# A change to a kernel

A Trainium2 kernel in Tile. Each change is traced through the code before it is run; then its result is given, and at the end why.

## The inputs

From the reference program:

~~~python
D_MODEL = 1024
BATCH = 1
SEQ = 4096
DEPTH = 1
CHUNK = 64
Q_BLOCK = 128
D_MIX = D_MODEL
W_ATTN = D_MIX // 2
W_RWKV = D_MIX - W_ATTN
ATTN_HEAD_DIM = 64
ATTN_HEADS = W_ATTN // (2 * ATTN_HEAD_DIM)
RWKV_HEAD_DIM = 64
RWKV_HEADS = W_RWKV // RWKV_HEAD_DIM
DECAY_LORA = max(32, int(round(1.8 * D_MODEL ** 0.5 / 32)) * 32)
AAA_LORA = max(32, int(round(1.8 * D_MODEL ** 0.5 / 32)) * 32)
RMS_EPS = 1e-6
SUBLN_EPS = 1e-5
GN_EPS = 1e-5 * RWKV_HEAD_DIM
SPLITS = (W_ATTN, W_ATTN, W_ATTN, W_ATTN,
          W_RWKV, W_RWKV, W_RWKV, DECAY_LORA, AAA_LORA, W_RWKV)
D_IN = sum(SPLITS)
SHIFT_WIDTH = 3 * W_RWKV + DECAY_LORA + AAA_LORA
kernel_name = "hymba_diffattn_rwkv7_chunk_causal"
_first_inputs = setup_inputs
_narrow_inputs = setup_inputs
~~~

The reference program's inputs, by name, type and shape:

~~~text
x: float32 [1, 4096, 1024]
norm_g: float32 [1, 1024]
w_in: float32 [1, 1024, 4224]
lambda_q1: float32 [1, 64]
lambda_k1: float32 [1, 64]
lambda_q2: float32 [1, 64]
lambda_k2: float32 [1, 64]
subln_g: float32 [1, 128]
shift_mu: float32 [1, 1664]
w0: float32 [1, 512]
w2: float32 [1, 64, 512]
a0: float32 [1, 512]
a2: float32 [1, 64, 512]
k_k: float32 [1, 512]
k_a: float32 [1, 512]
r_k: float32 [1, 8, 64]
ln_x_g: float32 [1, 512]
ln_x_b: float32 [1, 512]
w_out: float32 [1, 1024, 1024]
final_g: float32 [1024]
~~~

## The kernel

This version passes the check below. Parts that the changes do not touch are left out, as marked.

~~~python
import math
from contextlib import ExitStack
import concourse.bass as bass
import concourse.tile as tile
from concourse import mybir
from concourse.masks import make_identity
from concourse._compat import with_exitstack
F32 = mybir.dt.float32
F32R = mybir.dt.float32r
I32 = mybir.dt.int32
AF = mybir.ActivationFunctionType
ALU = mybir.AluOpType
AX = mybir.AxisListType
PSUM = bass.MemoryType.PSUM
DRAM = bass.MemoryType.DRAM
C_Q, C_K, C_V, C_GA, C_R, C_KB, C_VB, C_WA, C_GB = 0, 512, 1024, 1536, 2048, 2560, 3072, 3584, 3712
LAM_INIT = 0.8 - 0.6 * math.exp(-0.3 * 0)
NEG_HALF_E = -0.5 * math.exp(-0.5)
RMS_EPS = 1e-6
SUBLN_EPS = 1e-5
# ... lines 21 to 32 stand in the diff
def rr(ap):
    return ap.bitcast(F32R)
@with_exitstack
def hymba_kernel(
    ctx: ExitStack,
    tc: tile.TileContext,
    x, norm_g, w_in, lambda_q1, lambda_k1, lambda_q2, lambda_k2, subln_g, shift_mu,
    w0, w2, a0, a2, k_k, k_a, r_k, ln_x_g, ln_x_b, w_out, final_g,
    out,
    phases=(1, 2, 3),
    scratch=None,
):
    nc = tc.nc
    S, D = x.shape[1], x.shape[2]
    KD = D // 128
    NB = S // BT
    NU = S // 256
    x, out = x[0], out[0]
    w_in, w_out = w_in[0], w_out[0]
    cst = ctx.enter_context(tc.tile_pool(name="cst", bufs=1))
    dram = ctx.enter_context(tc.tile_pool(name="dram", bufs=1, space=DRAM))
    def scr(name, shape, dt=F32):
        if scratch is not None and name in scratch:
            return scratch[name]
        return dram.tile(shape, dt, name=name)
    q_d = scr("q_d", [4, 2, 2, 64, S])
    k_d = scr("k_d", [4, 2, 2, 64, S])
    v_d = scr("v_d", [S, 512])
    ga_d = scr("ga_d", [S, 512])
    rb_d = scr("rb_d", [4, 128, S])
    kb_d = scr("kb_d", [4, 128, S])
    wa_d = scr("wa_d", [128, S])
    vb_d = scr("vb_d", [S + 1, 512])
    gb_d = scr("gb_d", [S, 512])
    mix_d = scr("mix_d", [S, D])
    ws_d = scr("ws_d", [17, 4, 128, 1024])
# ... lines 69 to 74 left out
    def rsqrt(dst, src, scale, eps):
        n = src.shape[-1]
        nc.gpsimd.tensor_scalar(dst, src, scale, eps, ALU.mult, ALU.add)
        nc.gpsimd.tensor_tensor(dst, dst, mhalf[: src.shape[0], :n], ALU.pow)
# ... lines 79 to 88 left out
def _phase1(ctx, tc, nc, e):
    x, w_in, norm_g, shift_mu = e["x"], e["w_in"], e["norm_g"], e["shift_mu"]
    S, D, KD, NB, NU = e["S"], e["D"], e["KD"], e["NB"], e["NU"]
    ident, rsqrt = e["ident"], e["rsqrt"]
    q_d, k_d, v_d, ga_d = e["q_d"], e["k_d"], e["v_d"], e["ga_d"]
    rb_d, kb_d, wa_d, vb_d, gb_d, mix_d = e["rb_d"], e["kb_d"], e["wa_d"], e["vb_d"], e["gb_d"], e["mix_d"]
    ws_d = e["ws_d"]
    NT = BT // 256
    rp = ctx.enter_context(tc.tile_pool(name="rp", bufs=1))
    rt2 = ctx.enter_context(tc.tile_pool(name="rt2", bufs=W["tb1"]))
    sml = ctx.enter_context(tc.tile_pool(name="sml", bufs=2))
    c1 = ctx.enter_context(tc.tile_pool(name="c1", bufs=1))
    xp = ctx.enter_context(tc.tile_pool(name="xp", bufs=1))
    xtp = ctx.enter_context(tc.tile_pool(name="xtp", bufs=1))
    wsp = ctx.enter_context(tc.tile_pool(name="wsp", bufs=W["wb"]))
    pop = ctx.enter_context(tc.tile_pool(name="pop", bufs=1))
    stg = ctx.enter_context(tc.tile_pool(name="stg", bufs=W["sb"]))
    ps_g = ctx.enter_context(tc.tile_pool(name="ps_g", bufs=3, space=PSUM))
    ps_c = ctx.enter_context(tc.tile_pool(name="ps_c", bufs=1, space=PSUM))
    ps_y = ctx.enter_context(tc.tile_pool(name="ps_y", bufs=1, space=PSUM))
    ps_j = ctx.enter_context(tc.tile_pool(name="ps_j", bufs=W["pj"], space=PSUM))
    def pair_cols(dst, src):
        for hf in range(2):
            nc.sync.dma_start(dst[64 * hf:64 * hf + 64], src[0, 256 * hf:256 * hf + 256].rearrange("(p f) -> f p", p=4))
    def stack_rows(dst, src):
        for hf in range(2):
            lo = 256 * (1 - hf)
            nc.sync.dma_start(dst[64 * hf:64 * hf + 64], src[:, lo:lo + 256].to_broadcast([64, 256]))
    bg = {}
    xh = xtp.tile([128, KD, BT], F32R, name="xh")
    xl = xtp.tile([128, KD, BT], F32R, name="xl")
    assert NT == 2
    xraw = {}
    def x_load(b, t):
# ... lines 123 to 129 stand in the diff
    def x_norm(b, t, junk=None):
        for xv in xraw[b, t]:
            ss = sml.tile([128, 2], F32, tag="ss", name="ss")
            for hf in range(2):
                jk = ps_g.tile([128, 512], F32, tag="pg", name="jk") if junk is None else junk
                nc.scalar.activation(jk, xv[:, 512 * hf:512 * hf + 512], AF.Square, accum_out=ss[:, hf:hf + 1])
            rs = sml.tile([128, 1], F32, tag="rs", name="rs")
            nc.vector.tensor_tensor(rs, ss[:, 0:1], ss[:, 1:2], ALU.add)
            rsqrt(rs, rs, 1.0 / D, RMS_EPS)
            nc.vector.tensor_scalar_mul(xv, xv, rs)
    def x_trans(b, t):
        xs = xraw.pop((b, t))
        ts = slice(256 * t, 256 * t + 256)
        for k2 in range(KD // 2):
            pt = ps_g.tile([128, 2, 256], F32, tag="pg", name="pt")
            for kk in range(2):
                k = 2 * k2 + kk
                for s in range(2):
                    nc.tensor.transpose(pt[:, kk, 128 * s:128 * s + 128], xs[s][:, 128 * k:128 * k + 128], ident)
            for kk in range(2):
                k = 2 * k2 + kk
# ... lines 151 to 240 stand in the diff
            nc.scalar.activation(o, po, AF.Copy, scale=om_f[:, gi:gi + 1])
            mu = mu_f[:, gi:gi + 1]
            nc.vector.scalar_tensor_tensor(o[:, 1:512], in0=po[:, 0:511], scalar=mu, in1=o[:, 1:512], op0=ALU.mult, op1=ALU.add)
            nc.vector.scalar_tensor_tensor(o[:, 0:1], in0=carry[:, gi:gi + 1], scalar=mu, in1=o[:, 0:1], op0=ALU.mult, op1=ALU.add)
            nc.vector.tensor_copy(carry[:, gi:gi + 1], po[:, 511:512])
            nc.sync.dma_start(dst[:, t0:t0 + 512], o)
        return f
    def ev_split(dst, h, t0):
        def f(po):
            a = stg.tile([128, 512], F32R, tag="st", name="sh")
            b = stg.tile([128, 512], F32R, tag="st", name="sl")
            nc.scalar.copy(a, po)
            nc.vector.tensor_tensor(b, po, fr(a), ALU.subtract)
# ... lines 254 to 321 stand in the diff
    HELD = min(NB, W["held"])
# ... lines 323 to 340 stand in the diff
    UN = {}
    cdone, odone, bvd = [0], [0], [0]
    pre = {}
    def tmp(nm):
        return rt2.tile([128, 2, 256], F32, tag="tmp", name=nm)
    def load_rk(u, hp):
        t0 = 256 * u
        p2 = slice(2 * hp, 2 * hp + 2)
        rr_, kr = tmp("rr"), tmp("kr")
        nc.sync.dma_start(rr_, rb_d[p2, :, t0:t0 + 256].rearrange("j p t -> p j t"))
        nc.sync.dma_start(kr, kb_d[p2, :, t0:t0 + 256].rearrange("j p t -> p j t"))
        return rr_, kr
    def p_load(u):
        wa = sml.tile([128, 256], F32, tag="wa", name="wa", bufs=1)
        nc.sync.dma_start(wa, wa_d[:, 256 * u:256 * u + 256])
        pre[u] = (wa, load_rk(u, 0))
    p1done, gsdone = [0], [0]
    PU = {}
    def p1_unit(u):
        while odone[0] < 2 * (u - 2) or cdone[0] < 4 * (u - 1) or gsdone[0] < u:
            yield 1
        ARF = rp.tile([128, 4, 4, 2, 64], F32, tag="ARF", name="ARF", bufs=2)
        WC = sml.tile([128, 4, 4], F32, tag="WC", name="WC", bufs=3)
        BON = sml.tile([128, 4, 4], F32, tag="BON", name="BON", bufs=3)
        RN = sml.tile([128, 4, 4], F32, tag="RN", name="RN", bufs=3)
        rnv = RN.rearrange("p (a b) j -> p a b j", b=2)
        wa, nx = pre.pop(u)
# ... lines 368 to 371 left out
        for i in range(2):
            hi, lo = slice(64 * i, 64 * i + 64), slice(64 - 64 * i, 128 - 64 * i)
            nc.scalar.copy(wah[i][hi], wa[hi])
            nc.vector.tensor_tensor(wah[i][lo], wa[hi], fr(wah[i][hi]), ALU.subtract)
        yield W["a0"]
        for hp in range(2):
            p2 = slice(2 * hp, 2 * hp + 2)
            rv, kr = nx
            pw = ps_g.tile([128, 2, 256], F32, tag="pg", name="pw")
            pa = ps_g.tile([128, 2, 256], F32, tag="pg", name="pa")
            for j in range(2):
                for i, po in enumerate((pw, pa)):
                    nc.tensor.matmul(po[:, j], lrh[i][:, 2 * hp + j], wah[i], start=True, stop=False)
                    nc.tensor.matmul(po[:, j], lrl[i][:, 2 * hp + j], wah[i], start=False, stop=True)
            q2 = tmp("q2")
# ... lines 387 to 389 left out
            lw = tmp("lw")
            tha = tmp("tha")
# ... lines 392 to 411 left out
            f = tmp("f")
# ... lines 413 to 428 left out
            nc.vector.tensor_tensor(arv[:, :, 1], v3(rv), ec[:, :, 1:65], ALU.mult)
            rk = rv
            nc.gpsimd.tensor_tensor(rk, rv, km, ALU.mult)
# ... lines 432 to 435 left out
            for hf in range(2):
                sl = slice(64 * hf, 64 * hf + 64)
                nc.vector.tensor_tensor(bkv[sl, :, 1 - hf], v3(km)[sl], v3(en)[sl], ALU.mult)
# ... lines 439 to 441 left out
            for hf in range(2):
                sl = slice(64 * hf, 64 * hf + 64)
                nc.vector.scalar_tensor_tensor(bkv[sl, :, hf], in0=v3(tha)[sl], scalar=-0.5, in1=v3(en)[sl], op0=ALU.mult, op1=ALU.mult)
# ... lines 445 to 451 left out
            yield W["ba"]
            bov = BON.rearrange("p (a b) j -> p a b j", b=2)
            for par in range(2):
                for hf in range(2):
                    nc.scalar.copy(bov[64 * hf:64 * hf + 64, :, par, p2], pbn[64 * par:64 * par + 64, :, :, 1 - hf])
            yield W["a9"]
        PU[u] = (ARF, WC, BON, RN, BKF)
    def p2_unit(u):
        while u not in PU:
            yield 1
        ARF, WC, BON, RN, BKF = PU.pop(u)
# ... lines 463 to 465 left out
        for c in range(4):
            while cdone[0] < 4 * u + c + 1 - W["gb"]:
                yield 1
            GS[c] = rp.tile([128, 4, 2, 128], F32, tag="GS", name="GS", bufs=W["gb"])
            bkt[c] = rp.tile([128, 4, 128], F32, tag="bkt", name="bkt", bufs=W["gb"])
            pgs = [ps_g.tile([128, 4, 128], F32, tag="pg", name="pgg") for _ in range(2)]
            for j in range(4):
                for h in range(2):
                    sl = slice(64 * h, 64 * h + 64)
                    nc.tensor.matmul(
                        pgs[h][:, j], BKF[sl, j, c].rearrange("p s t -> p (s t)"),
                        ARF[sl, j, c].rearrange("p s t -> p (s t)"), start=True, stop=True)
# ... lines 478 to 485 left out
            nc.scalar.copy(bkt[c], pbk)
            for q in range(4):
                sl = slice(32 * q, 32 * q + 32)
                nc.scalar.copy(DG[sl, 4 * c:4 * c + 4], GS[c][sl, :, q // 2, 32 * (q % 2):32 * (q % 2) + 32])
# ... lines 490 to 495 left out
        nc.gpsimd.iota(TL, pattern=[[1, 32], [-2, 16]], base=0, channel_multiplier=0, allow_small_or_imprecise_dtypes=True)
# ... lines 497 to 521 left out
        while cdone[0] < 4 * (u - 1):
            yield
        Zs = rp.tile([128, 16, 32], F32, tag="e2", name="Zs", bufs=3)
        nc.scalar.copy(Zs[32:64], pz[32:64])
        nc.vector.tensor_copy(Zs[96:128], pz[96:128])
        for q in range(4):
            sl = slice(32 * q, 32 * q + 32)
            nc.scalar.copy(TT[sl, :, 32 * (q % 2):32 * (q % 2) + 32], DT[sl])
        for c in range(4):
            for h in range(2):
                sl = slice(64 * h, 64 * h + 64)
                nc.gpsimd.tensor_scalar(GS[c][sl, :, h, 0:64], ARF[sl, :, c, 0], 1.0, 0.0, ALU.mult, ALU.add)
# ... lines 534 to 542 left out
        nc.scalar.copy(TT[0:32, :, 32:64], pt[0:32])
# ... lines 544 to 547 left out
    def load_v(g):
        t0 = 128 * g
        vs = rp.tile([128, 2, 256], F32, tag="vs", name="vs", bufs=2)
        vp = rp.tile([128, 2, 256], F32, tag="vp", name="vp", bufs=1)
        for hf in range(2):
            cl = slice(256 * (1 - hf), 256 * (1 - hf) + 256)
            sl = slice(64 * hf, 64 * hf + 64)
            nc.sync.dma_start(vs[sl], vb_d[t0 + 1:t0 + 129, cl].rearrange("(c p) d -> p c d", p=64))
            nc.sync.dma_start(vp[sl], vb_d[t0:t0 + 128, cl].rearrange("(c p) d -> p c d", p=64))
        return vs, vp
    def shift_v(vs, vp):
        nc.gpsimd.tensor_tensor(vp, vp, vs, ALU.subtract)
# ... lines 560 to 563 left out
    def fill_v(svu, vs, c):
        src = vs[:, c].rearrange("p (o n) -> p o n", o=1)
        lo = svu[0:64].rearrange("p (a b) j d -> p a b (j d)", b=2)[:, :, 1]
        hi = svu[64:128].rearrange("p (a b) j d -> p a b (j d)", b=2)[:, :, 0]
        nc.scalar.copy(lo, src[0:64].broadcast_to([64, 2, 256]))
        nc.vector.tensor_copy(hi, src[64:128].broadcast_to([64, 2, 256]))
    posts = []
    def c_stream():
# ... lines 572 to 575 left out
        py = None
        for ch in range(4 * NU):
            u, c = divmod(ch, 4)
            while u not in UN:
# ... lines 580 to 582 left out
                pl = ps_y.tile([128, 2, 4, 64], F32, tag="py", name="pl").rearrange("p a b c -> p (a b c)")
                nc.tensor.matmul(pl[:, 0:1], orow, lam, start=True, stop=True)
                nc.vector.tensor_copy(e["nlam"], pl[:, 0:1])
            if c % 2 == 0:
                while odone[0] < ch // 2 - 1:
                    yield
                if vnext is not None:
                    vs = vnext
                else:
                    vs, vp = load_v(ch // 2)
                    yield W["c0"]
# ... lines 594 to 600 left out
            if c % 2 == 1 and vnext is not None:
# ... lines 602 to 612 left out
            for j in range(4):
                for h in range(2):
                    sl = slice(64 * h, 64 * h + 64)
                    nc.tensor.matmul(pu[sl, j], TT[sl, 4 * c + j], xs[sl, j], start=True, stop=True)
            if c % 2 == 0:
                py = ps_y.tile([128, 2, 4, 64], F32, tag="py", name="py")
            for j in range(4):
                for h in range(2):
                    sl = slice(64 * h, 64 * h + 64)
                    ot = slice(64 * (1 - h), 64 * (1 - h) + 64)
                    nc.tensor.matmul(py[ot, c % 2, j], ARF[sl, j, c, 1], svu[sl, h, j],
                                     start=(c % 2 == 0 and j == 0), stop=False, skip_group_check=True)
# ... lines 625 to 627 left out
            if vnext is None and ch + 2 < 4 * NU and c % 2 == 0 and bvd[0] >= ch // 2 and done_r[0] * BT >= 64 * (ch + 4):
                vnext, vp = load_v(ch // 2 + 1)
            yield W["c5"]
            for h in range(2):
                sl = slice(64 * h, 64 * h + 64)
                nc.vector.tensor_tensor(svu[sl, 2 + h], pu[sl], RN[sl, c].rearrange("p (j o) -> p j o", o=1).to_broadcast([64, 4, 64]), ALU.mult)
# ... lines 634 to 637 left out
            for j in range(4):
                for h in range(2):
                    sl = slice(64 * h, 64 * h + 64)
                    ot = slice(64 * (1 - h), 64 * (1 - h) + 64)
                    nc.tensor.matmul(py[ot, c % 2, j], GS[c][:, j, h, 64:128], svu[:, 2 + h, j],
                                     start=False, stop=(c % 2 == 1 and j == 3), skip_group_check=True)
                if j == 1:
                    yield W["c7"]
            for h in range(2):
                sl = slice(64 * h, 64 * h + 64)
                nc.vector.tensor_tensor(nsv[sl, h], pst[sl], svu[sl, h], ALU.add)
            for h in range(2):
                sl = slice(64 * h, 64 * h + 64)
                nc.vector.tensor_tensor(nsv[sl, h], nsv[sl, h], WC[sl, :, c:c + 1].to_broadcast([64, 4, 64]), ALU.mult)
            if c % 2 == 1 and vnext is not None:
# ... lines 653 to 655 left out
            if c % 2 == 1:
                posts.append((ch // 2, py, vs, BON))
            cdone[0] += 1
            if c == 3:
                UN.pop(u)
    def g8(a):
        return a.rearrange("p c (j d) -> p (c j) d", d=64)
    def o_stream():
        for g in range(2 * NU):
            while not posts:
                yield
            _, py, vs, BON = posts.pop(0)
            t0, c2 = 128 * g, g % 2
            yv = pop.tile([128, 2, 256], F32, tag="yv", name="yv")
            nc.scalar.copy(yv, py.rearrange("p c j d -> p c (j d)"))
            bon = BON[:, 2 * c2:2 * c2 + 2].rearrange("p c (j o) -> p (c j) o", o=1)
            bv = pop.tile([128, 2, 256], F32, tag="bv", name="bv")
# ... lines 673 to 680 left out
            sq = pop.tile([128, 2, 256], F32, tag="sq", name="sq")
# ... lines 682 to 686 left out
            gb = pop.tile([128, 2, 256], F32, tag="sq", name="gb")
            for hf in range(2):
                cl = slice(256 * (1 - hf), 256 * (1 - hf) + 256)
                nc.sync.dma_start(gb[64 * hf:64 * hf + 64], gb_d[t0:t0 + 128, cl].rearrange("(c p) d -> p c d", p=64))
            yield W["o3"]
            yield W["o4"]
            nc.vector.tensor_tensor(g8(yv), g8(yv), vr.unsqueeze(2).broadcast_to([128, 8, 64]), ALU.mult)
            nc.vector.tensor_tensor(yv, yv, lng.unsqueeze(1).broadcast_to([128, 2, 256]), ALU.mult)
            yield W["o5"]
            nc.vector.tensor_tensor(yv, yv, bv, ALU.add)
            nc.vector.scalar_tensor_tensor(yv.rearrange("p c d -> p (c d)"), in0=yv.rearrange("p c d -> p (c d)"), scalar=0.5, in1=gb.rearrange("p c d -> p (c d)"), op0=ALU.mult, op1=ALU.mult)
            for hf in range(2):
                sl = slice(64 * hf, 64 * hf + 64)
                cl = 512 + 256 * (1 - hf)
                nc.sync.dma_start(mix_d[t0:t0 + 128, cl:cl + 256].rearrange("(c p) d -> p c d", p=64), yv[sl])
            odone[0] += 1
            yield W["o6"]
    def p1_stream():
        for u in range(NU):
            while done_r[0] * BT < 256 * (u + 1):
                yield 1
            p_load(u)
            yield W["ld"]
            yield from p1_unit(u)
    def p2_stream():
        for u in range(NU):
            yield from p2_unit(u)
    for n, (kind, b) in enumerate(order):
# ... lines 715 to 738 stand in the diff
    pair_cols(mu_f[:, 1:5], shift_mu[:, 0:512])
    pair_cols(mu_f[:, 5:9], shift_mu[:, 512:1024])
    om_f = c1.tile([128, 9], F32, name="om_f")
    nc.vector.tensor_scalar(om_f, mu_f, -1.0, 1.0, ALU.mult, ALU.add)
    carry = c1.tile([128, 9], F32, name="carry")
    nc.vector.memset(carry, 0.0)
    for _ in range(W["ms"]):
        next(mg)
    mu_v = c1.tile([128, 256], F32, name="mu_v")
    stack_rows(mu_v, shift_mu[:, 1024:1536])
    lng = c1.tile([128, 256], F32, name="lng")
    stack_rows(lng, e["ln_x_g"])
    lnb = c1.tile([128, 256], F32, name="lnb")
    stack_rows(lnb, e["ln_x_b"])
    w0h = c1.tile([128, 4], F32, name="w0h")
    pair_cols(w0h, e["w0"])
    nc.vector.tensor_scalar_mul(w0h, w0h, 0.5)
    a0h = c1.tile([128, 4], F32, name="a0h")
    pair_cols(a0h, e["a0"])
    nc.vector.tensor_scalar_mul(a0h, a0h, 0.5)
    kkg = c1.tile([128, 4], F32, name="kkg")
    pair_cols(kkg, e["k_k"])
# ... lines 761 to 767 left out
    w2a2 = tmp("w2a2").rearrange("p a (b d) -> p a b d", d=64).rearrange("p a (q h) d -> p (a q) h d", h=2)
# ... lines 769 to 774 left out
    for i in range(2):
        hi = slice(64 * i, 64 * i + 64)
        for k in range(2):
            nc.scalar.copy(lrh[i][64 * k:64 * k + 64], wlv[hi])
        for k in range(2):
            nc.vector.tensor_tensor(lrl[i][64 * k:64 * k + 64], wlv[hi], fr(lrh[i][hi]), ALU.subtract)
# ... lines 781 to 793 left out
    for hf in range(2):
        sl = gmask[64 * hf:64 * hf + 64]
        nc.gpsimd.affine_select(out=sl[:, 0], in_=sl[:, 0], pattern=[[1, 64]], compare_op=ALU.is_gt, fill=0.0, base=0, channel_multiplier=-1)
        nc.gpsimd.affine_select(out=sl[:, 1], in_=sl[:, 1], pattern=[[1, 64]], compare_op=ALU.is_ge, fill=0.0, base=0, channel_multiplier=-1)
# ... lines 798 to 801 left out
    nc.gpsimd.iota(lane, pattern=[[0, 1]], base=0, channel_multiplier=1)
# ... lines 803 to 808 left out
    nc.sync.dma_start(vb_d[0:1, :], TTs[0].rearrange("p a b -> p (a b)")[0:1, 0:512])
    lt = pop.tile([128, 512], F32, tag="yv", name="lt")
    lv = lt[0:1, 0:256].rearrange("o (i d) -> o i d", i=4)
    for i, n in enumerate(("lambda_q1", "lambda_k1", "lambda_q2", "lambda_k2")):
# ... lines 813 to 820 left out
    orow = pop.tile([128, 512], F32, tag="bv", name="orow")[0:1, 0:128]
    nc.vector.memset(orow, 1.0)
    nc.vector.tensor_tensor(lam, ls[:, 1:2], ls[:, 0:1], ALU.subtract)
    nc.vector.tensor_scalar_add(lam, lam, -LAM_INIT)
    with ExitStack():
        side = [p1_stream(), p2_stream(), c_stream(), o_stream()]
        wait = {g: 0 for g in side}
        dfl = dict(zip(side, W["df"]))
        def tick():
            for g in list(side):
# ... lines 831 to 833 left out
                try:
                    wait[g] = (next(g) or dfl[g]) - 1
                except StopIteration:
                    side.remove(g)
        for _ in mg:
            tick()
        while side:
# ... lines 841 to 844 left out
def _phase2(ctx, tc, nc, e):
    S = e["S"]
    ident, mhalf, zcol, nlam = e["ident"], e["mhalf"], e["zcol"], e["nlam"]
    q_d, k_d, v_d, ga_d, mix_d = e["q_d"], e["k_d"], e["v_d"], e["ga_d"], e["mix_d"]
    NR = S // 128
    NKB = S // 1024
    c2 = ctx.enter_context(tc.tile_pool(name="c2", bufs=1))
    qp = ctx.enter_context(tc.tile_pool(name="qp", bufs=4))
    sml = ctx.enter_context(tc.tile_pool(name="sml2", bufs=8))
# ... lines 854 to 858 left out
    kk = ctx.enter_context(tc.tile_pool(name="kk", bufs=4))
# ... lines 860 to 862 left out
    ps_o = ctx.enter_context(tc.tile_pool(name="ps_o", bufs=1, space=PSUM))
# ... lines 864 to 875 left out
    assert sorted(flat) == [(h, i) for h in range(4) for i in range(NR)]
# ... lines 877 to 879 left out
    def op(eng, cost, fn, deps=(), prio=5, lat=None):
        o = Op()
        o.eng, o.cost, o.fn, o.prio = eng, cost, fn, prio
        o.deps = [d for d in dict.fromkeys(deps) if d is not None]
        o.lat = {"PE": 290, "SP": 2200}.get(eng, 130) if lat is None else lat
# ... lines 885 to 887 left out
        for d in o.deps:
            d.outs.append(o)
        o.start = o.end = None
        ops.append(o)
        return o
    RING = 96
    XW = W["xw"]
    RT = RING // 2 * 128
# ... lines 896 to 900 left out
    def load_k(h, b):
        k = (kk if b else kk0).tile([128, 2, 1024], F32, tag="k", name="k")
# ... lines 903 to 905 left out
    def load_v(h, b):
        v = (vv if b else vv0).tile([128, 8, 128], F32, tag="v", name="v")
        nc.sync.dma_start(v, v_d[1024 * b:1024 * b + 1024, 128 * h:128 * h + 128].rearrange("(n p) d -> p n d", p=128))
        vt[h, b] = v
    def load_q(h, i2):
        ta = qp.tile([128, 2, 256], F32, tag="ta", name="ta")
        tb = qp.tile([128, 2, 256], F32, tag="tb", name="tb")
        for i in range(2):
            src = q_d[h, i].rearrange("m d t -> d m t")[:, :, 256 * i2:256 * i2 + 256]
            nc.sync.dma_start(ta[64 * i:64 * i + 64], src)
            nc.sync.dma_start(tb[64 - 64 * i:128 - 64 * i], src)
        qt[h, i2] = (ta, tb)
    class Feed:
        def __init__(self, keys_of, load, cap, cost, lead):
            self.uses, self.ops, self.prev = {}, {}, {}
            order, hist = [], {}
            for n, r in enumerate(flat):
                for k in keys_of(r):
                    if k not in self.prev:
                        c, bufs = cap(k)
                        hs = hist.setdefault(c, [])
                        self.prev[k] = hs[-bufs] if len(hs) >= bufs else None
                        hs.append(k)
                        order.append(k)
            self.load, self.cost = load, cost
        def get(self, k):
            if k not in self.ops:
                p = self.prev[k]
                self.ops[k] = op("SP", self.cost, lambda: self.load(*k), self.uses.get(p, ()))
            return self.ops[k]
        def use(self, k, o):
            self.uses.setdefault(k, []).append(o)
# ... lines 938 to 941 left out
    def spans(off, n, w):
        res, c = [], 0
        while c < n:
            x = min(n - c, w - c % w, RT - (off + c) % RT)
            res.append((c, (off + c) % (RING * 128), x))
            c += x
        return res
    owner = [None] * RING
    fins = []
    qks, ts, pvs, evs, ttrs = [], [], [], [], []
    prog = {}
    state = {}
    pos = 0
    nrow = {}
    for t, sr in enumerate(srows):
        tot = sum(i + 1 for _, i in sr)
# ... lines 958 to 962 left out
    for ri, (h, i) in enumerate(flat):
        nk = 128 * (i + 1)
        off = pos
        pos = (pos + nk) % (RING * 128)
        st = {}
        t, acc, tot = nrow[h, i]
        nw = (nk + 1023) // 1024 + 1
        gate = fins[ri - 7] if ri >= 7 else None
        ql = QF.get((h, i // 2))
        rt = []
        def a_row(st=st):
# ... lines 974 to 979 left out
            st["ss"] = sml.tile([128, 1], F32, tag="ss2", name="ss")
        qs = slice(128 * (i % 2), 128 * (i % 2) + 128)
        nmx = 0
        for b in range(i // 8 + 1):
            n = min(1024, nk - 1024 * b)
            kl = KF.get((h, b))
            slots = [((off // 128) + 8 * b + j) % RING for j in range(n // 128)]
            wdeps = [owner[x] for x in slots]
            cuts = [(c, ro, x) for c, ro, x in spans(off, nk, 1024) if 1024 * b <= c < 1024 * b + n]
            for m in range(2):
                def qk(h=h, i=i, b=b, m=m, n=n, st=st, qs=qs, first=(b == 0 and m == 0), a_row=a_row):
                    if first:
# ... lines 992 to 994 left out
                    for c in range(0, n, 512):
                        w = min(512, n - c)
                        k = kt[h, b]
                        nc.tensor.matmul(ps[:, c:c + w], rr(ta[:, m, qs]), rr(k[:, m, c:c + w]), start=True, stop=False)
                        nc.tensor.matmul(ps[:, c:c + w], rr(tb[:, m, qs]), rr(k[:, m, c:c + w]), start=False, stop=True)
                    st["ps", b, m] = ps
                q = op("PE", sum(2 * min(512, n - c) / 2.4 + 6 for c in range(0, n, 512)), qk,
                       [ql, kl, gate, ttrs[-2] if len(ttrs) >= 2 else None], lat=W["pelat"])
                prog[q] = t + (acc + 8 * b + m * n / 256) / tot
                qks.append(q)
                KF.use((h, b), q)
                QF.use((h, i // 2), q)
                for ci, (c, ro, x) in enumerate(cuts):
# ... lines 1008 to 1014 left out
                    rt.append(tt)
                ttrs.append(tt)
            nmx += len(cuts)
        def f_nm(st=st, n=nmx):
            nc.vector.tensor_reduce(st["nm"], st["mx"][:, :, :n], AX.X, ALU.max, negate=True)
        nm = op("DVE", 75, f_nm, rt, prio=0)
        ex, le = [], 0
        for c, ro, x in spans(off, nk, XW if ri < len(flat) - W["xn"] else W["xl"]):
            for m in range(2):
                def f_ex(m=m, ro=ro, x=x, st=st, j=le):
                    nc.scalar.activation(rg(m, ro, x), rg(m, ro, x), AF.Exp, bias=st["nm"][:, m:m + 1],
                                         accum_out=st["lp"][:, m, j:j + 1])
                ex.append(op("ACT", 0.833 * x + 280, f_ex, [nm], prio=5))
            le += 1
        def f_ls(st=st, n=le):
            nc.vector.tensor_reduce(st["ls"], st["lp"][:, :, :n], AX.X, ALU.add)
        def f_rl(st=st):
            nc.vector.reciprocal(st["rl"], st["ls"])
        def f_rho(st=st):
# ... lines 1034 to 1039 left out
        for c, ro, x in spans(off, nk, W["cw"]):
# ... lines 1041 to 1044 left out
            cb.append((c, x, op("DVE", x / 0.96 + 130, f_cb, [rho], prio=2)))
        ng = (i + 4) // 4
        pv = None
        for g in range(ng):
            n = min(4, i + 1 - 4 * g)
            def f_t(g=g, n=n, off=off, st=st):
                tp = ps_t.tile([128, 4, 128], F32, tag="tp", name="tp")
                for j in range(n):
                    c = (off + 512 * g + 128 * j) % (RING * 128)
                    nc.tensor.transpose(tp[:, j], rg(0, c, 128), ident)
                st["tp", g] = tp
            tq = op("PE", 110 * n, f_t,
                    [y for c, x, y in cb if c < 512 * g + 128 * n and c + x > 512 * g] + [evs[-W["tb"]] if len(evs) >= W["tb"] else None],
                    lat=W["pelat"])
            prog[tq] = t + W["lag2"] + (acc + 4 * g) / tot
            ts.append(tq)
            for j in range(n):
                owner[((off // 128) + 4 * g + j) % RING] = tq
            def f_ev(g=g, n=n, st=st):
                pt = pp.tile([128, 4, 128], F32, tag="pt", name="pt", bufs=W["pb"])
                nc.scalar.copy(pt[:, :n], st.pop(("tp", g))[:, :n])
                st["pt", g] = pt
            ev = op("ACT", 107 * n + 52, f_ev, [tq, pvs[-W["pb"]] if len(pvs) >= W["pb"] else None], prio=1)
            evs.append(ev)
            def f_pv(g=g, n=n, h=h, i=i, st=st):
                if g == 0:
                    st["po"] = ps_o.tile([128, 128], F32, tag="po", name="po")
                pt = st.pop(("pt", g))
                for j in range(n):
                    kb = 4 * g + j
                    nc.tensor.matmul(st["po"], pt[:, j], vt[h, kb // 8][:, kb % 8], start=(kb == 0), stop=(kb == i))
            vl = VF.get((h, g // 2))
            dp = [ev, vl, pv]
            if g == 0:
                dp.append(state.get("o1"))
            pv = op("PE", 218 * n, f_pv, dp, lat=W["pelat"])
            prog[pv] = t + W["lag2"] + (acc + 4 * g) / tot - 0.01
            pvs.append(pv)
            VF.use((h, g // 2), pv)
        def f_ga(h=h, i=i, st=st):
            st["ga"] = pp.tile([128, 128], F32, tag="ga", name="ga")
            nc.sync.dma_start(st["ga"], ga_d[128 * i:128 * i + 128, 128 * h:128 * h + 128])
        def f_g1(st=st):
            nc.gpsimd.tensor_tensor(st["ga"], st["ga"], sgc, ALU.mult)
        def f_o1(st=st):
            st["o1"] = pp.tile([128, 128], F32, tag="o1", name="o1")
            nc.scalar.activation(st["o1"], st["po"], AF.Copy, scale=st["rl"][:, 0:1])
        def f_sq(st=st):
            st["oq"] = pp.tile([128, 128], F32, tag="oq", name="oq")
            nc.scalar.activation(st["oq"], st["o1"], AF.Square, accum_out=st["ss"])
        def f_s1(st=st):
            nc.gpsimd.tensor_scalar(st["ss"], st["ss"], 1.0 / 128, SUBLN_EPS, ALU.mult, ALU.add)
        def f_s2(st=st):
            nc.gpsimd.tensor_tensor(st["ss"], st["ss"], mhalf[:, :1], ALU.pow)
        def f_g2(st=st):
            nc.gpsimd.tensor_scalar(st["ga"], st["ga"], st["ss"], 0.0, ALU.mult, ALU.add)
        def f_oq(st=st):
            nc.gpsimd.tensor_tensor(st["oq"], st["o1"], st["ga"], ALU.mult)
        late = ri >= len(flat) - W["le"]
# ... lines 1104 to 1114 left out
        fins.append(op("ACT", 60, f_st, [o], prio=0, lat=2200) if late else op("SP", 700, f_st, [o], prio=0))
# ... lines 1116 to 1119 left out
    def release(o):
        rdy[o] = max([d.end + (d.lat if d.eng != o.eng else SELF[d.eng]) for d in o.deps], default=0.0)
        ready[o.eng].append(o)
    n0 = 0
    for o in ops:
        if o.eng == "SP" and not o.deps and n0 < W["l0"]:
            n0 += 1
            o.cost = o.lat = 0
        if o.left == 0:
            release(o)
    order = []
    while len(order) < len(ops):
        be, bt = None, None
        for k, l in ready.items():
            if l:
                x = max(free[k], min(rdy[o] for o in l))
                if bt is None or x < bt:
# ... lines 1137 to 1156 left out
def _phase3(ctx, tc, nc, e):
    S, D, KD = e["S"], e["D"], e["KD"]
    ident, rsqrt, x, out, w_out, mix_d = e["ident"], e["rsqrt"], e["x"], e["out"], e["w_out"], e["mix_d"]
    NR = S // 128
    c3a = ctx.enter_context(tc.tile_pool(name="c3a", bufs=1, reuse_waits="tile"))
    jp = ctx.enter_context(tc.tile_pool(name="jp3", bufs=3, reuse_waits="tile"))
    sml = ctx.enter_context(tc.tile_pool(name="sml3", bufs=24, reuse_waits="tile"))
    c3b = ctx.enter_context(tc.tile_pool(name="c3b", bufs=1, reuse_waits="tile"))
    c3c = ctx.enter_context(tc.tile_pool(name="c3c", bufs=1, reuse_waits="tile"))
    c3d = ctx.enter_context(tc.tile_pool(name="c3d", bufs=1, reuse_waits="tile"))
# ... lines 1167 to 1169 left out
    xp = ctx.enter_context(tc.tile_pool(name="xp3", bufs=6, reuse_waits="tile"))
    c3e = ctx.enter_context(tc.tile_pool(name="c3e", bufs=1, reuse_waits="tile"))
    ps_t = ctx.enter_context(tc.tile_pool(name="ps_t3", bufs=3, space=PSUM, reuse_waits="tile"))
    ps_o = ctx.enter_context(tc.tile_pool(name="ps_o3", bufs=4, space=PSUM, reuse_waits="tile"))
# ... lines 1174 to 1192 left out
    def proj(r):
        mh, ml = mt.pop(r)
        xv = xi.pop(r)
        for f in range(2):
            po = ps_o.tile([128, 512], F32, tag="po", name="po")
# ... lines 1198 to 1203 left out
            if r == NR - 1:
                if f == 0:
                    jk = jp.tile([128, D], F32, tag="jk", name="jk")
                    s2 = sml.tile([128, 2], F32, tag="ss3", name="s2")
                nc.scalar.activation(jk[:, fs], xv[:, fs], AF.Square, accum_out=s2[:, f:f + 1])
        if r < NR - 1:
            jk = jp.tile([128, D], F32, tag="jk", name="jk")
            ss = sml.tile([128, 2], F32, tag="ss3", name="ss")[:, 0:1]
            nc.scalar.activation(jk, xv, AF.Square, accum_out=ss)
        else:
            ss = s2[:, 0:1]
# ... lines 1215 to 1224 left out
    raw = []
    wl = [c3e.tile([128, D], F32R, name=f"wol{KD - 1 - k}") for k in range(KD)][::-1]
    for k in range(KD):
        raw.append((c3a if k < 5 else c3b).tile([128, D], F32, name=f"wr{k}"))
# ... lines 1229 to 1231 left out
    for k in range(KD):
        wh.append((c3b if k < 1 else c3c if k < 3 else c3d).tile([128, D], F32R, name=f"woh{k}"))
# ... lines 1234 to 1254 left out
def kernel(**inputs):
# ... lines 1256 to 1262 left out
    for name in _INS:
        a = _np.ascontiguousarray(inputs[name])
        arrays[f"in_{name}_dram"] = a
        args.append(nc.dram_tensor(f"in_{name}_dram", a.shape, _mybir.dt.from_np(a.dtype), kind="ExternalInput").ap())
    for i, (shape, dtype) in enumerate(_OUTS):
        dt = _mybir.dt.from_np(_np.dtype(dtype))
        args.append(nc.dram_tensor(f"out_{i}_dram", shape, dt, kind="ExternalOutput").ap())
# ... lines 1270 to 1274 left out
~~~

## The check

Each version is built for the chip and then run in the instruction-level simulator with its race detector on. The run must end, and the outputs must be finite and agree with the reference within bounds. A version can fail by a data race, a semaphore race, a deadlock, NaN or inf, wrong values, a read of memory that it has not written, or a refusal by the build. The simulator fills memory that was never written with NaN and refuses most reads of bytes that still belong to an earlier tile. Tile gives a tile its slot at its first write; tiles of one tag take their slots in the order in which the code first writes them, while other ready work may be reordered; a deadlock over slots is found when the kernel is built.

## Change 1, to the kernel above

~~~diff
--- before.py
+++ after.py
@@ -21,12 +21,12 @@
 GN_EPS = 1e-5 * 64
 BT = 512
 W = dict(
-    xn=2, xl=1024, sw=1024, np=2, le=3, l0=8, gb=5, pj=3, sb=4, wb=6, tb1=7, wm=0,
+    xn=2, xl=1024, sw=1024, np=2, le=3, l0=8, gb=5, pj=3, sb=4, wb=8, tb1=7, wm=0,
     xw=2048, cw=512, pl=1, pelat=330, tb=3, pb=3, lag2=2.0, ms=40, a0=2, a1=2, a2=2, a3=2,
     a4=2, a5=2, a6=2, a7=2, a8=2, a9=2, b0=2, b1=2, b2=2, b3=2, b4=2, b5=2,
     b6=2, b7=2, b8=1, b9=1, c0=10, c1=8, c2=2, c3=2, c4=1, c5=1, c6=2, c7=3,
     c8=2, o0=2, o1=4, o2=2, o3=4, o4=2, o5=2, o6=1, held=5, el=1, pz=18, ld=14,
-    ba=2, df=[2, 2, 2, 2],
+    ba=2, spr=1, lag=8, df=[2, 2, 2, 2],
 )
 def fr(ap):
     return ap.bitcast(F32)
@@ -123,7 +123,7 @@
         xs = []
         for s in range(2):
             r0 = b * BT + t * 256 + s * 128
-            xv = xp.tile([128, D], F32, tag=f"xv{t}{s}", name="xv")
+            xv = xp.tile([128, D], F32, tag=f"xv{s}", name="xv")
             nc.sync.dma_start(xv, x[r0:r0 + 128, :])
             xs.append(xv)
         xraw[b, t] = xs
@@ -151,90 +151,85 @@
                 nc.scalar.activation(xh[:, k, ts], pt[:, kk], AF.Copy, scale=g_t[:, k:k + 1])
                 nc.vector.scalar_tensor_tensor(xl[:, k, ts], in0=pt[:, kk], scalar=g_t[:, k:k + 1], in1=fr(xh[:, k, ts]), op0=ALU.mult, op1=ALU.subtract)
             yield
-    wq = []
-    wt, wr, wkey = {}, {}, {}
-    def w_tile(i, q):
-        w = wsp.tile([128, 2, 2, 256], F32R, tag="w", name="w")
-        wt[i, q] = (w[:, 0], w[:, 1])
-        return w
-    def w_kept(i, q):
-        n = wq[i][1]
-        return ws_d[wkey[wq[i][0][0][0]], q][:, :4 * n].rearrange("p (a k c) -> p a k c", a=2, k=2)
-    def w_raw(i, q):
-        if i >= len(wq) or not wq[i][2]:
+    RING = W["wb"]
+    jobs, tiles, first_tile = [], [], []
+    wt, wkey, seen = {}, {}, {}
+    nprep, nuse = [0], [0]
+    def w_kept(n):
+        key, q, _, _, _, w = tiles[n]
+        return ws_d[key, q % 4][:, :4 * w].rearrange("p (a k c) -> p a k c", a=2, k=2)
+    pend, age = [], [0]
+    def prep():
+        n = nprep[0]
+        if n >= len(tiles):
             return
-        cols, n, _ = wq[i]
-        raw = stg.tile([128, 2, 256], F32, tag="st", name="raw")
-        src = w_in[256 * q:256 * q + 256, :].rearrange("(k p) c -> p k c", p=128)
-        if len(cols) == 1:
-            c, w = cols[0]
-            nc.sync.dma_start(raw[:, :, 0:w], src[:, :, c:c + w])
+        nprep[0] += 1
+        _, q, cols, fresh, _, w = tiles[n]
+        t = wsp.tile([128, 2, 2, 256], F32R, tag="w", name="w")
+        wt[n] = t
+        if not fresh:
+            nc.sync.dma_start(fr(t[:, :, :, :w]), w_kept(n))
+            return
+        raw = t[:, 1]
+        if cols[0][1] == 512:
+            nc.sync.dma_start(raw.rearrange("p k c -> p (k c)"), rr(w_in[128 * q:128 * q + 128, cols[0][0]:cols[0][0] + 512]))
         else:
-            rv = raw.rearrange("p k (i u c) -> p k i u c", i=2, u=2)
-            for kk in range(2):
-                for uu, (c, w) in enumerate(cols):
-                    nc.sync.dma_start(rv[:, kk, :, uu], src[:, kk, c:c + w].rearrange("p (i c) -> p i c", i=2))
-        wr[i, q] = raw
-    def w_split(i, q):
-        if i >= len(wq) or not wq[i][2]:
-            return
-        n = wq[i][1]
-        raw = wr.pop((i, q))
-        w = w_tile(i, q)
-        nc.scalar.copy(w[:, 0, :, :n], raw[:, :, :n])
-        nc.vector.tensor_tensor(w[:, 1, :, :n], raw[:, :, :n], fr(w[:, 0, :, :n]), ALU.subtract)
-        nc.sync.dma_start(w_kept(i, q), fr(w[:, :, :, :n]))
-    def w_load(i, q):
-        if i >= len(wq) or wq[i][2]:
-            return
-        n = wq[i][1]
-        w = w_tile(i, q)
-        nc.sync.dma_start(fr(w[:, :, :, :n]), w_kept(i, q))
-    def w_start(i):
-        w_load(i, 0)
-        w_load(i, 1)
-        for q in range(3):
-            w_raw(i, q)
-    def w_hook(i, first, last, k):
-        if last and k == 1:
-            w_load(i + 1, 2)
-        if last and k == 3:
-            w_load(i + 1, 3)
-        if first and k == 2:
-            w_split(i + 1, 0)
-            w_raw(i + 1, 3)
-        if first and k == 5:
-            w_split(i + 1, 1)
-        if last and k == 5:
-            w_split(i + 1, 2)
-        if last and k == 6:
-            w_split(i + 1, 3)
-    def mm3(po, ah, al, bh, bl, k, start=None):
-        nc.tensor.matmul(po, ah, bh, start=(k == 0) if start is None else start, stop=False, skip_group_check=start is not None)
-        nc.tensor.matmul(po, ah, bl, start=False, stop=False, skip_group_check=start is not None)
-        nc.tensor.matmul(po, al, bh, start=False, stop=(k == KD - 1), skip_group_check=start is not None)
-    def fm_groups(i, parts, evacs):
+            src = rr(w_in[256 * q:256 * q + 256, :]).rearrange("(k p) c -> p k c", p=128)
+            if len(cols) == 1:
+                c, cw = cols[0]
+                nc.sync.dma_start(raw[:, :, 0:cw], src[:, :, c:c + cw])
+            else:
+                rv = raw.rearrange("p k (i u c) -> p k i u c", i=2, u=2)
+                for kk in range(2):
+                    for uu, (c, cw) in enumerate(cols):
+                        nc.sync.dma_start(rv[:, kk, :, uu], src[:, kk, c:c + cw].rearrange("p (i c) -> p i c", i=2))
+        pend.append((n, age[0]))
+    def split():
+        n, _ = pend.pop(0)
+        t, w = wt[n], tiles[n][5]
+        nc.scalar.copy(t[:, 0, :, :w], fr(t[:, 1, :, :w]))
+        nc.vector.tensor_tensor(t[:, 1, :, :w], fr(t[:, 1, :, :w]), fr(t[:, 0, :, :w]), ALU.subtract)
+        if tiles[n][4]:
+            nc.sync.dma_start(w_kept(n), fr(t[:, :, :, :w]))
+    def weight(n):
+        age[0] += 1
+        while pend and (pend[0][0] <= n + 1 or pend[0][1] + W["lag"] <= age[0]):
+            split()
+        return wt[n]
+    def release(n):
+        assert n == nuse[0], (n, nuse[0])
+        nuse[0] += 1
+        wt.pop(n)
+        prep()
+    def mm3(po, ah, al, bh, bl, k):
+        nc.tensor.matmul(po, ah, bh, start=(k == 0), stop=False)
+        nc.tensor.matmul(po, ah, bl, start=False, stop=False)
+        nc.tensor.matmul(po, al, bh, start=False, stop=(k == KD - 1))
+    def fm_groups(n0, parts, evacs):
         for p, c0 in enumerate(parts):
             po = ps_j.tile([128, BT], F32, tag="pj", name="pjf")
             sl = slice(c0, c0 + 128)
             for k in range(KD):
-                h, l = wt[i, k // 2]
-                mm3(po, h[:, k % 2, sl], l[:, k % 2, sl], xh[:, k], xl[:, k], k)
-                w_hook(i, p == 0, p == len(parts) - 1, k)
+                w = weight(n0 + k // 2)
+                mm3(po, w[:, 0, k % 2, sl], w[:, 1, k % 2, sl], xh[:, k], xl[:, k], k)
+                if p == len(parts) - 1 and k % 2 == 1:
+                    release(n0 + k // 2)
                 yield
             evacs[p](po)
-    def tm_group(i, t, evac, side_x=None):
-        po = ps_j.tile([128, 2, 256], F32, tag="pj", name="pjt")
+    def tm_part(n0, ss, evac, last, side_x=None):
+        pos = [ps_j.tile([128, BT], F32, tag="pj", name="pjt") for _ in ss]
         for k in range(KD):
-            h, l = wt[i, k // 2]
-            for s in range(2):
-                sl = slice(256 * t + 128 * s, 256 * t + 128 * s + 128)
-                mm3(po[:, s], xh[:, k, sl], xl[:, k, sl], h[:, k % 2], l[:, k % 2], k, start=(k == 0 and s == 0))
-            w_hook(i, t == 0, t == NT - 1, k)
-            if side_x is not None and k % 2 == 1:
-                next(side_x, None)
-            yield
-        evac(po)
+            for s, po in zip(ss, pos):
+                w = weight(n0 + k)
+                sl = slice(128 * s, 128 * s + 128)
+                mm3(po, xh[:, k, sl], xl[:, k, sl], w[:, 0].rearrange("p a c -> p (a c)"), w[:, 1].rearrange("p a c -> p (a c)"), k)
+                if last and s == ss[-1]:
+                    release(n0 + k)
+                if side_x is not None:
+                    next(side_x, None)
+                yield
+        for s, po in zip(ss, pos):
+            evac(s)(po)
     def ev_shift(gi, dst, t0):
         def f(po):
             o = stg.tile([128, 512], F32, tag="st", name="st")
@@ -254,68 +249,73 @@
             for i, o in enumerate((a, b)):
                 nc.sync.dma_start(dst[h, i].rearrange("m d t -> (m d) t")[:, t0:t0 + 512], fr(o))
         return f
-    def ev_tok(dst, c0, t0, gate):
+    def ev_tok(dst, t0, gate):
         def f(po):
-            o = stg.tile([128, 2, 256], F32, tag="st", name="st")
+            o = stg.tile([128, 512], F32, tag="st", name="st")
             if gate:
                 nc.scalar.activation(o, po, AF.Tanh, scale=0.5)
                 nc.vector.scalar_tensor_tensor(o, in0=o, scalar=1.0, in1=po, op0=ALU.add, op1=ALU.mult)
             else:
                 nc.scalar.copy(o, po)
-            nc.sync.dma_start(dst[t0:t0 + 256, c0:c0 + 256].rearrange("(a p) c -> p a c", p=128), o)
+            nc.sync.dma_start(dst[t0:t0 + 128, :], o)
         return f
+    def paced(g, steps):
+        for n in range(64):
+            if n in steps:
+                next(g, None)
+            yield
+    def x_half1(b):
+        yield
+        x_norm(b, 1)
+        yield
+        yield from x_trans(b, 1)
+    def x_half0(b):
+        yield from x_trans(b, 0)
+        x_load(b, 1)
+        yield
     def tile_job(i, kind, parts, evs, nxt):
-        w_start(i + 1)
+        n0 = first_tile[i]
         if kind == "f":
             assert not bg
-            yield from fm_groups(i, parts, [ev(0) for ev in evs])
-        else:
-            if nxt is not None:
-                for t in range(NT):
-                    x_norm(nxt, t)
-            sx = None
-            for t in range(NT):
-                if t in bg:
-                    yield from bg.pop(t)
-                yield from tm_group(i, t, evs[0](t), sx)
-                if nxt is not None:
-                    if t == 0:
-                        sx = x_trans(nxt, 0)
-                    elif t == 1:
-                        yield from sx
-                        bg[1] = x_trans(nxt, 1)
-        for q in range(4):
-            wt.pop((i, q))
+            yield from fm_groups(n0, parts, [ev(0) for ev in evs])
+            return
+        if nxt is not None:
+            x_norm(nxt, 0)
+        half1 = bg.pop(1, None)
+        side = paced(x_half1(half1), (1, 3, 5, 7, 9, 11, 13)) if half1 is not None else None
+        for s in range(2):
+            yield from tm_part(n0, (s,), evs[0], False, side)
+        if side is not None:
+            for _ in side:
+                pass
+        side = paced(x_half0(nxt), (1, 3, 5, 7, 8)) if nxt is not None else None
+        yield from tm_part(n0, (2, 3), evs[0], True, side)
+        if nxt is not None:
+            for _ in side:
+                pass
+            bg[1] = nxt
     def tiles_r(b):
         T0 = b * BT
-        r = [([(C_WA, 128)], 128, "f", [0], [lambda t2: ev_shift(0, wa_d, T0 + 512 * t2)])]
+        tok = lambda base, dst, gate: ([(base, 512)], 256, "t", None, [lambda s: ev_tok(dst, T0 + 128 * s, gate)])
+        r = [tok(C_VB, vb_d[1:], False)]
         for base, dst, g0 in ((C_R, rb_d, 1), (C_KB, kb_d, 5)):
             for j in range(2):
                 evs = [
                     (lambda t2, i=i, j=j, g0=g0, dst=dst: ev_shift(g0 + 2 * j + i, dst[2 * j + i], T0 + 512 * t2)) for i in range(2)
                 ]
                 r.append(([(base + 128 * j, 128), (base + 256 + 128 * j, 128)], 256, "f", [0, 128], evs))
-        if b:
-            r.append(r.pop(0))
-        for base, dst, gate in ((C_VB, vb_d[1:], False), (C_GB, gb_d, True)):
-            for j in range(2):
-                r.append(([(base + 256 * j, 256)], 256, "t", None,
-                          [lambda t, j=j, dst=dst, gate=gate: ev_tok(dst, 256 * j, T0 + 256 * t, gate)]))
-        if b:
-            r.insert(0, r.pop(5))
+        r.append(([(C_WA, 128)], 128, "f", [0], [lambda t2: ev_shift(0, wa_d, T0 + 512 * t2)]))
+        r.append(tok(C_GB, gb_d, True))
         return r
     def tiles_a(b):
         T0 = b * BT
-        r = []
+        tok = lambda base, dst, gate: ([(base, 512)], 256, "t", None, [lambda s: ev_tok(dst, T0 + 128 * s, gate)])
+        r = [tok(C_V, v_d, False)]
         for base, dst in ((C_Q, q_d), (C_K, k_d)):
             for j in range(2):
                 evs = [(lambda t2, i=i, j=j, dst=dst: ev_split(dst, 2 * j + i, T0 + 512 * t2)) for i in range(2)]
                 r.append(([(base + 256 * j, 256)], 256, "f", [0, 128], evs))
-        for base, dst, gate in ((C_V, v_d, False), (C_GA, ga_d, True)):
-            for j in range(2):
-                r.append(([(base + 256 * j, 256)], 256, "t", None,
-                          [lambda t, j=j, dst=dst, gate=gate: ev_tok(dst, 256 * j, T0 + 256 * t, gate)]))
-        r.insert(0, r.pop(4))
+        r.append(tok(C_GA, ga_d, True))
         return r
     done_r = [0]
     order = []
@@ -323,18 +323,16 @@
     for b in range(NB - HELD):
         order += [("r", b), ("a", b)]
     order += [("r", b) for b in range(NB - HELD, NB)] + [("a", b) for b in reversed(range(NB - HELD, NB))]
-    tl = []
     def main():
-        for t in range(NT):
-            yield from x_trans(0, t)
-        for q in range(4):
-            w_split(0, q)
-            if q == 0:
-                w_raw(0, 3)
-        for i, (k, parts, evs, nxt, pre, rdone) in enumerate(tl):
+        x_norm(0, 0)
+        yield from x_trans(0, 0)
+        x_load(0, 1)
+        bg[1] = 0
+        for _ in range(RING - 3):
+            prep()
+        for i, (k, parts, evs, nxt, pre, rdone) in enumerate(jobs):
             if pre is not None:
-                for t in range(NT):
-                    x_load(pre, t)
+                x_load(pre, 0)
             yield from tile_job(i, k, parts, evs, nxt)
             if rdone:
                 done_r[0] += 1
@@ -715,24 +713,26 @@
         ts = tiles_r(b) if kind == "r" else tiles_a(b)
         nb = order[n + 1][1] if n + 1 < len(order) else b
         for m, (cols, w, k, parts, evs) in enumerate(ts):
-            kept = cols[0][0] in wkey
-            wkey.setdefault(cols[0][0], len(wkey))
-            wq.append((cols, w, not kept))
+            c = cols[0][0]
+            seen[c] = seen.get(c, 0) + 1
+            first_tile.append(len(tiles))
+            for q in range(4 if k == "f" else 8):
+                key = (c, q // 4)
+                wkey.setdefault(key, len(wkey))
+                keep = 1 + wkey[c, 0] % 2 if W["spr"] else 1
+                tiles.append((wkey[key], q, cols, seen[c] <= keep, seen[c] == keep, w))
             nxt = nb if (m == len(ts) - 1 and nb != b) else None
             pre_b = nb if (m == len(ts) - 2 and nb != b) else None
-            tl.append((k, parts, evs, nxt, pre_b, kind == "r" and m == len(ts) - 1))
+            jobs.append((k, parts, evs, nxt, pre_b, kind == "r" and m == len(ts) - 1))
     x_load(0, 0)
     g_t = c1.tile([128, KD], F32, name="g_t")
     nc.sync.dma_start(g_t, norm_g[0].rearrange("(k p) -> p k", p=128))
-    for q in range(3):
-        w_raw(0, q)
-    x_load(0, 1)
+    for _ in range(3):
+        prep()
     if W["wm"]:
         pwm = ps_j.tile([128, 2, 256], F32, tag="pj", name="pwm").rearrange("p a b -> p (a b)")
         for _ in range(W["wm"]):
             nc.tensor.matmul(pwm[:, 0:128], ident, ident, start=True, stop=True)
-    x_norm(0, 0)
-    x_norm(0, 1, rt2.tile([128, 512], F32, tag="tmp", name="jk"))
     mg = main()
     mu_f = c1.tile([128, 9], F32, name="mu_f")
     nc.sync.dma_start(mu_f[:, 0:1], shift_mu[0, 1536:1664].rearrange("(p o) -> p o", o=1))
~~~

### Trace

1. Hunks in order.
- `W`: `wb` 6 to 8 (pool `wsp`, tag "w"); new `spr=1`, `lag=8`.
- `x_load`: tags `xv{t}{s}` become `xv{s}`; two slots in `xp` (bufs=1) instead of four.
- Weight code: raw weights land in `t[:, 1]` of an F32R tile and are split in place; ring driven by `prep`, `split`, `weight`, `release`; `ws_d[key, q % 4]`.
- `fm_groups`, `tm_part`: "pj" tiles [128, 512], in `tm_part` one per token slice.
- `ev_tok`: [128, 512] stage, 128 rows stored.
- `paced`, `x_half0`, `x_half1`, `tile_job`: new placement of x load, norm, transpose.
- `tiles_r`, `tiles_a`: token jobs 512 wide, new order.
- `main` and setup: priming of the ring, `tiles` table, `x_norm(0, 0)` moved into `main`.

2. Space. A "w" slot is 2·2·256·4 = 4096 B; two more add 8192 B. Two [128, 1024] fp32 tags go, freeing 8192 B. Net SBUF change is zero. "pj" tiles stay 2048 B, one bank, three slots; `tm_part(n0, (2, 3), ...)` holds two. The evacuations of s=0 and s=1 are written before, so the third and fourth tiles get slots.

3. Keys of `ws_d` (17 by 4). r job list: VB 2 keys, R 2, KB 2, WA 1, GB 2 = 9. a list: V 2, Q 2, K 2, GA 2 = 8. Total 17, indices 0..16; `q % 4` stays below 4. Width 4·256 = 1024, or 512 for WA. In bounds.

4. Keeping. Keys: VB 0, R 2 and 3, KB 4 and 5, WA 6, GB 7, V 9, Q 11 and 12, K 13 and 14, GA 15. `keep = 1 + wkey[c, 0] % 2` is 1 for even keys, 2 for odd. With keep 2, visits 1 and 2 are fresh, visit 2 stores, visit 3 loads. Is a load written before its store? Store is in `split` of tile n, forced by `weight(n)`; the reload tile sits at least 36 tiles later (an r list is 8+16+4+8 = 36 tiles), and `prep` runs 8 ahead. The store comes first.

5. Ring. Setup preps 3, `main` preps `RING - 3` = 5: tiles 0..7 fill eight slots. `release(n)` follows the last `mm3` on tile n and preps n+8 into the freed slot. First job: s=0 and s=1 use tiles 0..7 without release; part (2, 3) releases k at s=3. The assert holds: order n0, n0+1, and so on; "f" jobs release n0+0..3 at k = 1, 3, 5, 7 of the last part. `weight(n)` splits every pending tile with index ≤ n+1; `pend` is in rising order, so tile n is always split before use. At the end `prep` returns on `n >= len(tiles)`.

6. Weight layout. Token job: tile q holds rows 128q..128q+127, 512 columns, as `(k c)`; `w[:, 0].rearrange("p a c -> p (a c)")` is 512 moving columns into one bank. `split` with w=256 covers the whole half. WA: cw=128, written `raw[:, :, 0:128]`, split `:w` = 128, read `sl` 0:128. No unwritten byte is read. `mm3(po, xh, xl, wh, wl)` gives hh, h·l, l·h, with `start=(k == 0)` on a bank of its own.

7. x slots. Start: `x_load(0,0)`, `x_norm(0,0)`, `x_trans(0,0)`, then `x_load(0,1)` reuses `xv0`, `xv1` after their readers are written. Job 0, s=0 and s=1 read columns 0..255 only. `side` gets 16 steps there: n=1 the bare yield, n=3 `x_norm(b,1)`, n=5, 7, 9, 11 the four transpose groups, n=13 the end. The drain follows, so columns 256..511 are written before part (2, 3).

8. Block change. Order with NB=8, HELD=5: r0 a0 r1 a1 r2 a2 r3..r7 a7..a3. `x_load(pre, 0)` comes at the second-to-last job; half 1 was consumed in the first job of the block, so the slots are free. In the last job `x_norm(nxt, 0)` runs, `bg` is empty, s=0 and s=1 read the old half 0, then `x_half0` overwrites columns 0..255 at n = 1, 3, 5, 7 while part (2, 3) reads 256..511. n=8 issues `x_load(nxt, 1)`. Every list starts with a token job, which pops `bg[1]`, so `assert not bg` holds. r7 to a7 has `nb == b`, nothing pending. The matmul reads and the evacuation writes of `xh` are tile accesses that Tile orders.

9. Moved reads of names. `g_t` is loaded before `main` first runs. `x_norm` uses "pg" as junk, never held over a yield. `done_r` rises after the GB job, last in the list, so WA, R, KB, VB, GB stores are all written earlier. The shift jobs still run b ascending, so `carry` chains. `carry`, `mu_f`, `om_f` are written before the first `next(mg)`. `vb_d[1:]` rows T0+128s reach 4095 of 4096 at the end.

10. Queues. The `prep` DMA on Sync waits for PE to free a slot; the matmuls concerned are written earlier and depend only on work written earlier. The kept store waits on earlier Scalar and Vector work. No cycle shows.

11. Operand legality of the new raw load. The destination `t[:, 1]` is float32r, the source is `rr(w_in[...])`, and the issuing engine is `nc.sync`. The Trainium skill, page "DMA: Bandwidth & Descriptors", states that a float32r source is read as float32, so a float32r destination always counts as a cast, and that casting DMAs are restricted at build time to GpSimd. The bitcast of the source therefore does not make the two sides equal. The reload line avoids this with `fr(t[:, :, :, :w])`; the raw lines have no `fr` on `raw`. The first such DMA is `nc.sync.dma_start(raw.rearrange("p k c -> p (k c)"), rr(w_in[...]))`, reached at the first `prep()` in setup, tile 0 being fresh with width 512. This is a cast on the SP queue.

12. In-place split. `nc.scalar.copy(t[:, 0], fr(t[:, 1]))` rounds to float32r; the subtract overwrites `t[:, 1]` elementwise with identical patterns, both inputs from partition 0, after the copy. Were the load to round, the low part would vanish and precision would drop; that lies behind step 11.

13. Weighing. Ring, keys, x slots and PSUM use close in steps 2 to 10. The one fault is the float32r destination on a Sync DMA, met on every schedule at the first `prep()`. The forecast is a refusal by the build; the remaining chance is that the equal dtypes on both sides are accepted as a plain copy, in which case the rest of the trace points to a pass.

Verdict before the run: the build refuses it (chance of passing: 42 in 100).

### Result

The version was refused by the build.

~~~text
ValueError: only gpsimd can initiate dmas that cast (dtypes that differ, or float32r to float32r), but attempted to cast in_=AP(tensor=DRamTensorHandle(name='in_w_in_dram', shape=VecI64([1, 1024, 4224]), dtype=dt.float32r, base_partition=0, manual_sbuf_range=None, manual_base_name=None, donated_from=None), offset=3072, ap=[[4224, 128], [1, 512]], const_val=None, runtime_checks=(), dep_tracking_offset=None) to out=AP(tensor=Tile(name='w_128', shape=VecI64([128, 2, 2, 256]), dtype=dt.float32r, base_partition=0, manual_sbuf_range=None, manual_base_name=None, donated_from=None), offset=512, ap=[[1024, 128], [1, 512]], const_val=None, runtime_checks=(), dep_tracking_offset=None)
  line 81, in hymba_kernel: phase1(tc, nc, locals())
  line 88, in phase1: _phase1(ctx, tc, nc, e)
  line 731, in _phase1: prep()
  line 175, in prep: nc.sync.dma_start(raw.rearrange("p k c -> p (k c)"), rr(w_in[128 * q:128 * q + 128, cols[0][0]:cols[0][0] + 512]))
~~~

## Trying a fix

Step 11 found this. The message's `w_128`, dtype float32r at offset 512, is `t[:, 1]`; `in_w_in_dram`, float32r at offset 3072 (`C_VB`), is the `rr(w_in[...])` source. The three raw `nc.sync.dma_start` calls share these views, so both sides of all three must become float32.

~~~diff
--- before.py
+++ after.py
@@ -171,9 +171,9 @@
             nc.sync.dma_start(fr(t[:, :, :, :w]), w_kept(n))
             return
-        raw = t[:, 1]
+        raw = fr(t[:, 1])
         if cols[0][1] == 512:
-            nc.sync.dma_start(raw.rearrange("p k c -> p (k c)"), rr(w_in[128 * q:128 * q + 128, cols[0][0]:cols[0][0] + 512]))
+            nc.sync.dma_start(raw.rearrange("p k c -> p (k c)"), w_in[128 * q:128 * q + 128, cols[0][0]:cols[0][0] + 512])
         else:
-            src = rr(w_in[256 * q:256 * q + 256, :]).rearrange("(k p) c -> p k c", p=128)
+            src = w_in[256 * q:256 * q + 256, :].rearrange("(k p) c -> p k c", p=128)
             if len(cols) == 1:
                 c, cw = cols[0]
~~~

With `raw` viewed through `fr` and `w_in` read as float32, every raw load is a plain copy on Sync and keeps all bits for `split`, which already reads through `fr`. Slots, bytes and order are unchanged: eight "w" slots, eight PSUM banks. The matmuls still read halves written as float32r by `split`. The remaining risk is a hidden fault in the ring, the in-place split or the shared x slots; a recount finds none, so a pass is likely. Chance of passing: 86 in 100.

The patched version was refused by the build.

~~~text
DOES NOT COMPILE: [INTERNAL_ERROR] [NCC_INLA001] Unhandled exception with message: === BIR verification failed ===
Reason: Instruction output is consumed by FP32r matmult I-221 but is not rounded to FP32r
Instruction: I-129
Opcode: DMACopy
Instruction Source: (DMACopy: I-129)Source Kernel "kernel:"File "kernel.py",line 175
Output index: 0
Argument AP:
Access Pattern: [[1024,128],[1,512]]
Offset: 512
Memory Location: {w_128}@SB<0,181952>(128x4096)#Internal DebugInfo: <w_128||[128, 2, 2, 256]>
[cut]
~~~

### A second try, on top of the first

The first fault is gone: the cast refusal no longer shows and line 175 builds. A second rule that it hid now refuses. DMACopy I-129 fills `w_128` at offset 512, `t[:, 1]`, and the back end holds it against matmul I-221, which consumes that tile as FP32r; the later subtract in `split` does not excuse the unrounded write. The rest is cut. The changed line is `raw = t[:, 1]`: before the change `w_in` landed in a float32 `stg` tile, and only rounded writes and kept copies from `ws_d` entered "w". Raw data needs such a tile again; a converting load would lose the low part. `stg` has four slots, `ev_split` takes two, and priming leaves eight tiles unsplit, so, as a cautious choice that fits the slots in code order, at most two raw tiles may be pending. For that, `prep` must split older ones before taking another.

~~~diff
--- before.py
+++ after.py
@@ -171,5 +171,7 @@
             nc.sync.dma_start(fr(t[:, :, :, :w]), w_kept(n))
             return
-        raw = fr(t[:, 1])
+        while len(pend) > 1:
+            split()
+        raw = stg.tile([128, 2, 256], F32, tag="st", name="raw")
         if cols[0][1] == 512:
             nc.sync.dma_start(raw.rearrange("p k c -> p (k c)"), w_in[128 * q:128 * q + 128, cols[0][0]:cols[0][0] + 512])
@@ -184,10 +186,10 @@
                     for uu, (c, cw) in enumerate(cols):
                         nc.sync.dma_start(rv[:, kk, :, uu], src[:, kk, c:c + cw].rearrange("p (i c) -> p i c", i=2))
-        pend.append((n, age[0]))
+        pend.append((n, age[0], raw))
     def split():
-        n, _ = pend.pop(0)
+        n, _, raw = pend.pop(0)
         t, w = wt[n], tiles[n][5]
-        nc.scalar.copy(t[:, 0, :, :w], fr(t[:, 1, :, :w]))
-        nc.vector.tensor_tensor(t[:, 1, :, :w], fr(t[:, 1, :, :w]), fr(t[:, 0, :, :w]), ALU.subtract)
+        nc.scalar.copy(t[:, 0, :, :w], raw[:, :, :w])
+        nc.vector.tensor_tensor(t[:, 1, :, :w], raw[:, :, :w], fr(t[:, 0, :, :w]), ALU.subtract)
         if tiles[n][4]:
             nc.sync.dma_start(w_kept(n), fr(t[:, :, :, :w]))
~~~

No load from `w_in` touches a "w" tile any more, and the reload is the form that passed before. A raw tile is 2048 B, the size of an existing "st" slot, so space is unchanged. Two pending raw tiles plus the two of `ev_split` fill four slots. The first write of a fresh "w" tile moves into `split`, but at most eight are live in code order. A slot deadlock through left-out users of "st" is the main risk and seems small. Chance of passing: 83 in 100.

The patched version passed the check.

The run confirms that with both try patches applied the version passes; it was not run on a chip. The first patch removed the cast, but its forecast of a likely pass was wrong. The second cures the refusal by keeping `w_in` loads out of "w". The second try's "line 175 builds" says too much: the line passed the check for casts, but the back end's refusal names this same line 175. The second patch gives up the load into `t[:, 1]` and the in-place split. Each raw load is still issued in the same `prep`, but at most two raws wait unsplit, so many splits come before `lag` is reached. No run of the patched version tested that "at most two raw tiles may be pending"; three were not tried in it. No other printed place needs mending.

## Why change 1 failed

Two rules decide the case. The first is that only gpsimd may start a DMA that casts, and float32r to float32r counts as one; it comes from the first refusal, and the Trainium skill, page "DMA: Bandwidth & Descriptors", agrees. Before the change, raw weights landed in an F32 `stg` tile, and the DMA into the weight tile in `w_load` went through `fr(...)`.

The second showed once the first fault was gone. What is loaded from an input such as `w_in` into a tile that an FP32r matmul consumes must be written as rounded FP32r, and the back end held the plain DMA from `w_in` against the tile although `split` overwrites those bytes before any matmul reads them. Viewing the destination as float32 therefore satisfies the first rule and breaks the second. The same separate `stg` tile protected the kernel before the change from both.

The reload from `ws_d` through `fr(...)` is also a plain DMA into a "w" tile, yet it passes before the change and in the patched version. The runs do not show why the back end accepts it.

On a chip. The build refuses this version, so no program exists and nothing reaches a chip.

The trace in hindsight. Step 11 decided the first refusal, naming the DMA and the rule, and it holds. The result settles the doubt in step 13: equal float32r dtypes on both sides are not accepted as a plain copy on Sync, so the 42 left for a pass was too generous against a rule the skill page states outright. The trace named no second fault, and the first try showed one: step 12 weighed the in-place split for order and precision, but not for whether the matmul operand has an unrounded writer. Step 13's "The one fault" therefore counted too few. The ring, the x slots and the PSUM use of steps 2 to 10 ran only in the patched version, which passed with raw tiles in "st" and earlier splits.

To carry over. When a change points a Sync or Scalar DMA at a float32r tile, check the dtype of the destination view: a float32r destination counts as a cast even with a float32r source, and casts are accepted only from GpSimd. Then check what the matmul reads: raw float32 input loaded into that tile through a float32 view can still be refused as unrounded, even if a later write rounds it in place, so load it into a float32 tile of its own.
